# A change to a kernel

A Trainium2 kernel in Tile. Each change is traced through the code before it is run; then its result is given, and at the end why.

## The inputs

From the reference program:

~~~python
D_MODEL = 1024
BATCH = 1
SEQ = 2048
DEPTH = 1
CHUNK = 64
N_MIXERS = 2
N_POOL_LAYERS = (DEPTH + N_MIXERS - 1) // N_MIXERS
N_GLA_LAYERS = DEPTH // N_MIXERS
POOL_WIDTH = D_MODEL
POOL_WINDOWS = (2, 4, 8, 16)
POOL_GROUPS = len(POOL_WINDOWS)
POOL_GROUP_DIM = POOL_WIDTH // POOL_GROUPS
GLA_HEADS = 4
GLA_KEY_WIDTH = D_MODEL // 2
GLA_VALUE_WIDTH = D_MODEL
GLA_HEAD_K = GLA_KEY_WIDTH // GLA_HEADS
GLA_HEAD_V = GLA_VALUE_WIDTH // GLA_HEADS
GLA_GATE_RANK = 16
GLA_GATE_NORMALIZER = 16.0
GLA_IN_WIDTH = 2 * GLA_KEY_WIDTH + 2 * GLA_VALUE_WIDTH + GLA_GATE_RANK
RMS_EPS = 1e-6
GRID_W = 64
NA_W = D_MODEL // 2
NA_HEAD_DIM = 64
NA_HEADS = NA_W // NA_HEAD_DIM
NA_KH = 8
NA_KW = 16
ML_W = D_MODEL // 2
ML_HEADS = 4
ML_HEAD_DIM = ML_W // ML_HEADS
MIX_W = NA_W + ML_W
ML_CHUNK = 64
CONV_W = 5
EPS = 1e-6
IN_SPLITS = (NA_W,) * 4 + (ML_W,) * 5 + (ML_HEADS,) * 4
IN_W = 4 * NA_W + 5 * ML_W + 4 * ML_HEADS
_drawn_inputs = setup_inputs
def setup_inputs(seed=0):
    out = dict(first_inputs(seed))
    for name, value in second_inputs(seed + 1).items():
        if name != "x":
            out[name + "_2"] = value
    return out
def setup_inputs(seed=0):
    import zlib
    import numpy as np
    out = dict(_drawn_inputs(seed))
    spreads = {}
    factors = {'norm_w': 3.917,
     'pool_group_b': 5.295,
     'final_norm_w': 2.858,
     'b_ada_2': 4.042,
     'norm_w_2': 2.854,
     'conv_b_2': 64.0,
     'rpb_2': 8.0,
     'ml_norm_w_2': 3.64}
    for name, (base, spread) in spreads.items():
        noise = np.random.default_rng([zlib.crc32(name.encode()), seed]).standard_normal(out[name].shape)
        drawn = base * np.exp(spread * noise) if base else spread * noise
        out[name] = __import__('jax').numpy.asarray(drawn.astype(out[name].dtype))
    for name, factor in factors.items():
        out[name] = (out[name] * factor).astype(out[name].dtype)
    return out
~~~

## The kernel

This version passes the check below. Parts that the changes do not touch are left out, as marked.

~~~python
from contextlib import ExitStack, contextmanager
import numpy as np
import concourse.bass as bass
from concourse import mybir
F32 = mybir.dt.float32
F32R = mybir.dt.float32r
I32 = mybir.dt.int32
AF = mybir.ActivationFunctionType
ALU = mybir.AluOpType
PSUM = bass.MemoryType.PSUM
DRAM = bass.MemoryType.DRAM
T = 2048
D = 1024
HT = 1024
NEG = -1.0e30
EPS = 1e-6
EMC = 4.0 * float(np.sqrt(128.0))
V_NW, V_GB, V_PS, V_FW, V_NW2, V_FN2 = 0, 8, 16, 24, 32, 40
V_BADA = 48
V_BIN = 72
V_CW = 96
V_CB = 136
V_MLN = 144
NV = 148
C_ID, C_MF, C_MB = 0, 128, 256
NCST = 384
C_CORR, C_CM = 0, 64
NCS2 = C_CM + 80
CM_COLS = ([i * 128 for i in range(8)] + [1536 + i * 128 for i in range(4)]
           + [2048 + i * 128 for i in range(8)] + [4096 + i * 128 for i in range(4)])
CMQ, CMK, CMZ, CMM, CMY = 0, 4, 8, 12, 20
ORD = (6, 7, 4, 5, 2, 3, 0, 1)
ZO = (0, 1, 2, 3, 4, 5, 6, 7)
NA2 = [("c", CMK), ("c", CMQ), ("c", CMK + 1), ("c", CMQ + 1), ("c", CMK + 2), ("c", CMQ + 2), ("c", CMK + 3), ("c", CMQ + 3), ("t", 0), ("t", 1)]
ML2 = [("c", CMM), ("t", 3), ("t", 2)] + [("c", CMM + i) for i in range(1, 8)]
PRJ = NA2 + ML2 + [("t", 4), ("t", 5)]
NAO = [(2, 0), (3, 0), (2, 1), (3, 1), (2, 2), (3, 2), (2, 3), (3, 3), (1, 0), (1, 1), (1, 2), (1, 3)]
MLO = [x for m in range(8) for x in ((0, 7 + m), (1, m))] + [(0, 15), (1, 8)]
LATE = 10
VL = 8
YN = (2, 2, 3, 4, 4, 5, 5, 5)
KR0 = (0, 4, 12, 20)
NKR = (12, 16, 16, 12)
KC0 = (0, 8, 24, 40)
KCW = (24, 32, 32, 24)
CC = (0, 1, 1, 2)
CCW = (24, 32, 24)
def body(nc, tc, a, out):
    ctx = ExitStack()
    def pool(name, **k):
        return ctx.enter_context(tc.tile_pool(name=name, **k))
    cp = pool("const", bufs=1)
    wp = pool("wts", bufs=2)
    dp = pool("dram", bufs=1, space=DRAM)
    pacc = pool("pacc", bufs=2, space=PSUM)
    pps = pool("pps", bufs=1, space=PSUM)
    def acc():
        return pacc.tile([128, 512], F32, name="acc", tag="acc")
    @contextmanager
    def prio(base):
        old = tc.cur_priority
        tc.cur_priority = base
        yield
        tc.cur_priority = old
    def ps(tag="mn"):
        return pps.tile([128, 512], F32, name="ps", tag=tag, bufs={"ms": 1, "mn": 2, "ns": 1, "nt": 1, "no": 1}[tag])
    vec = cp.tile([128, NV], F32, name="vec")
    nc.sync.dma_start(vec, a["vec"])
    cst = cp.tile([128, NCST], F32, name="cst")
    ident = cst[:, C_ID:C_ID + 128]
    ones = cp.tile([128, 128], F32, name="ones")
    nc.vector.memset(ones, 1.0)
    qb = cp.tile([128, 4], F32, name="qb")
    nc.vector.tensor_scalar(out=qb, in0=vec[:, V_BIN:V_BIN + 4], scalar1=0.125, scalar2=None, op0=ALU.mult)
    def col(c, n=1):
        return vec[:, c:c + n]
    d_wp = [dp.tile([128, 8, 128], F32, name=f"d_wp{j}") for j in range(8)]
    d_h = [[dp.tile([128, HT], F32, name=f"d_h{n}_{x}") for x in range(2)] for n in range(8)]
    d_q = [dp.tile([128, 4, 2, 512], F32, name=f"d_q{i}") for i in range(4)]
    d_k = [dp.tile([2, 2, 64, T], F32, name=f"d_k{i}") for i in range(4)]
    d_z = [[dp.tile([128, HT], F32, name=f"d_z{i}_{x}") for x in range(2)] for i in range(8)]
    d_ml = dp.tile([8, 128, T], F32, name="d_ml")
    d_nv = dp.tile([T, 1024], F32, name="d_nv")
    d_mv = dp.tile([T, 512], F32, name="d_mv")
    d_mo = dp.tile([T, 512], F32, name="d_mo")
    d_r = [dp.tile([128, T], F32, name=f"d_r{i}") for i in range(4)]
    d_rm = [dp.tile([4, 128, HT], F32, name=f"d_rm{x}") for x in range(2)]
    d_h1 = [dp.tile([128, 512], F32, name=f"d_h1_{c}") for c in range(16)]
    d_u = dp.tile([128, 128], F32, name="d_u")
    d_f = [dp.tile([128, HT], F32, name=f"d_f{n}") for n in range(8)]
    d_h2 = [dp.tile([128, HT], F32, name=f"d_h2_{k}") for k in range(8)]
    d_dc = dp.tile([2, 128, 1], F32, name="d_dc")
    d_ti = [dp.tile([8, 16, 23, CCW[x]], F32, name=f"d_ti{x}") for x in range(3)]
    d_tf = [dp.tile([8, 16, 15, CCW[x]], F32, name=f"d_tf{x}") for x in range(3)]
    mod = cp.tile([128, 24], F32, name="mod")
    cs = cp.tile([128, 8], F32, name="cs")
    def split(hi, lo, src, scale=None):
        if scale is None:
            nc.scalar.copy(hi, src)
            nc.vector.tensor_tensor(out=lo, in0=src, in1=hi.bitcast(F32), op=ALU.subtract)
        else:
            nc.scalar.activation(out=hi, in_=src, func=AF.Copy, scale=scale)
            nc.vector.scalar_tensor_tensor(out=lo, in0=src, scalar=scale, in1=hi.bitcast(F32), op0=ALU.mult,
                                           op1=ALU.subtract)
    def load_w(src, width=128, kparts=8, scale=None):
        kp = 4 if width == 128 else 2
        pieces = []
        for k0 in range(0, kparts, kp):
            raw = wp.tile([128, 544], F32, name="wraw", tag="wraw", bufs=2)[:, 0:kp * width]
            nc.sync.dma_start(raw, src[:, k0 * width:(k0 + kp) * width])
            w = wp.tile([128, 2, 544], F32R, name="whl", tag="whl", bufs=4)
            split(w[:, 0, 0:kp * width], w[:, 1, 0:kp * width], raw, scale)
            pieces.append(w)
        return lambda x, k: pieces[k // kp][:, x, (k % kp) * width:(k % kp) * width + width]
    def proj_ko(w, xs, tag=None, ks=range(8)):
        ps_ = [ps(t) for t in tag] if tag else [acc(), acc()]
        for k in ks:
            for b in range(2):
                s = slice(b * 512, b * 512 + 512)
                nc.tensor.matmul(ps_[b], w(0, k), xs[k][:, 0, s], start=(k == ks[0]), stop=False)
                nc.tensor.matmul(ps_[b], w(0, k), xs[k][:, 1, s], start=False, stop=False)
                nc.tensor.matmul(ps_[b], w(1, k), xs[k][:, 0, s], start=False, stop=(k == ks[-1]))
        return [(ps_[b], slice(b * 512, b * 512 + 512)) for b in range(2)]
    def proj_cm(w, xs, tag=None):
        for b in range(2):
            p = ps(tag) if tag else acc()
            s = slice(b * 512, b * 512 + 512)
            for k in range(8):
                nc.tensor.matmul(p, w(0, k), xs[k][:, 0, s], start=(k == 0), stop=False)
                nc.tensor.matmul(p, w(0, k), xs[k][:, 1, s], start=False, stop=False)
                nc.tensor.matmul(p, w(1, k), xs[k][:, 0, s], start=False, stop=(k == 7))
            yield p, s
    def rsqrt(pool_, v, shape, tag, last=None):
        y = pool_.tile(shape, F32, name=tag + "y", tag=tag + "y")
        t = pool_.tile(shape, F32, name=tag + "t", tag=tag + "t")
        yi = y.bitcast(I32)
        nc.vector.tensor_scalar(out=yi, in0=v.bitcast(I32), scalar1=1, scalar2=None, op0=ALU.logical_shift_right)
        nc.vector.tensor_scalar(out=yi, in0=yi, scalar1=-1.0, scalar2=float(0x5F3759DF), op0=ALU.mult, op1=ALU.add)
        for it in range(3):
            nc.vector.scalar_tensor_tensor(out=t, in0=y, scalar=-0.5, in1=y, op0=ALU.mult, op1=ALU.mult)
            nc.vector.tensor_tensor(out=t, in0=t, in1=v, op=ALU.mult)
            nc.vector.scalar_tensor_tensor(out=last if (last is not None and it == 2) else y, in0=t, scalar=1.5,
                                           in1=y, op0=ALU.add, op1=ALU.mult)
        return y if last is None else last
    def token_sums(*sq, n=8, tag="mn"):
        p = ps(tag) if tag else acc()
        for b in range(n):
            for x, q in enumerate(sq):
                nc.tensor.matmul(p[:, b:b + 1], q[:, b * 128:b * 128 + 128], ones[:, 0:1], start=(x == 0),
                                 stop=(x == len(sq) - 1))
        return p[:, 0:n]
    def bcast(r, dst, n=8, tag="mn"):
        nc.vector.tensor_tensor(out=dst.rearrange("p (b t) -> p b t", t=128), in0=ident[:, None, :].to_broadcast([128, n, 128]),
                                in1=r[:, :, None].to_broadcast([128, n, 128]), op=ALU.mult)
        for b0 in range(0, n, 4):
            p = ps(tag) if tag else acc()
            for b in range(4):
                nc.tensor.matmul(p[:, b * 128:b * 128 + 128], ones, dst[:, (b0 + b) * 128:(b0 + b) * 128 + 128],
                                 start=True, stop=True)
            nc.scalar.copy(dst[:, b0 * 128:b0 * 128 + 512], p)
    def fold(g, upool, whole=False):
        us = []
        if whole:
            u = upool(F32)
            g_ = bigt(512)
            for c in range(2):
                nc.sync.dma_start(u[:, c], a["uT"][g * 2 + c])
                nc.sync.dma_start(g_[:, c * 256:c * 256 + 256], a["gw"][g * 2 + c])
            todo = [(u[:, c], g_[:, c * 256:c * 256 + 256]) for c in range(2)]
        else:
            for c in range(2):
                raw = bigt()
                nc.sync.dma_start(raw, a["uT"][g * 2 + c])
                u = upool()
                split(u[:, 0], u[:, 1], raw)
                us.append(u)
            raw = bigt(512)
            for c in range(2):
                nc.sync.dma_start(raw[:, c * 256:c * 256 + 256], a["gw"][g * 2 + c])
            gw = bigt().bitcast(F32R).rearrange("p (x c n) -> p x c n", x=2, c=2)
            split(gw[:, 0].rearrange("p c n -> p (c n)"), gw[:, 1].rearrange("p c n -> p (c n)"), raw)
            todo = [(us[c][:, x], gw[:, y, c]) for c in range(2) for x, y in ((0, 0), (0, 1), (1, 0))]
        st = [bigt().rearrange("p (k n) -> p k n", n=256) for _ in range(2)]
        for k2 in range(4):
            p = ps("mn")
            for kk in range(2):
                k = k2 * 2 + kk
# ... lines 188 to 194 left out
    def ada_start(ct):
        nc.sync.dma_start(ct, bass.AP(tensor=a["c"].tensor, offset=0, ap=[[0, 128], [1, D]]))
        nc.scalar.activation(out=ct, in_=ct, func=AF.Silu)
    def ada_rows(j, ct, w):
        nc.sync.dma_start(w, a["wada"][j])
        nc.vector.tensor_tensor_reduce(out=w, in0=w, in1=ct, scale=1.0, scalar=0.0, op0=ALU.mult,
                                       op1=ALU.add, accum_out=mod[:, j:j + 1])
    def ada_end():
        nc.vector.tensor_tensor(out=mod, in0=mod, in1=col(V_BADA, 24), op=ALU.add)
        nc.vector.scalar_tensor_tensor(out=cs, in0=mod[:, 8:16], scalar=1.0, in1=col(V_NW2, 8), op0=ALU.add, op1=ALU.mult)
        nc.vector.tensor_tensor(out=cs, in0=cs, in1=col(V_FW, 8), op=ALU.mult)
    def tables(x, tb, cs2):
        if True:
            W = CCW[x]
# ... lines 209 to 223 left out
    def act_tile(dt=F32R):
        return ap.tile([128, 2, HT], dt, name="act", tag="act")
    def bigt(n=HT):
        return big.tile([128, HT + 16], F32, name="big", tag="big")[:, 0:n]
    tc.cur_priority = 1000000
    r1c = [cp.tile([128, 8], F32, name=f"r1c{x}") for x in range(2)]
    rrc = [cp.tile([128, 8], F32, name=f"rrc{x}") for x in range(2)]
    def h2_half(hf, rrb=None):
        hs = []
        for k in range(8):
            x = act_tile()
            if hf == 1:
                h = x[:, 1].bitcast(F32)
                nc.sync.dma_start(h, d_h2[k])
                nc.scalar.copy(x[:, 0], h)
                (nc.gpsimd if k % 4 == 3 else nc.vector).tensor_tensor(out=x[:, 1], in0=h, in1=x[:, 0].bitcast(F32),
                                                                       op=ALU.subtract)
# ... lines 241 to 250 left out
            else:
                nc.scalar.activation(out=h, in_=h, func=AF.Identity, bias=sh)
                nc.scalar.copy(x[:, 0], h)
                nc.gpsimd.tensor_tensor(out=x[:, 1], in0=h, in1=x[:, 0].bitcast(F32), op=ALU.subtract)
            hs.append(x)
        return hs
    def h2_early(k, rrb):
        h = bigt()
        nc.sync.dma_start(h, d_h[k][1])
        nc.vector.scalar_tensor_tensor(out=h, in0=h, scalar=cs[:, k:k + 1], in1=rrb, op0=ALU.mult, op1=ALU.mult)
        nc.scalar.activation(out=h, in_=h, func=AF.Identity, bias=mod[:, k:k + 1])
        nc.sync.dma_start(d_h2[k], h)
    with tc.tile_pool(name="b1y", bufs=8) as yp, tc.tile_pool(name="b1", bufs=1) as bp:
        halo = bp.tile([128, 8, 16], F32, name="halo")
        nc.vector.memset(halo, 0.0)
        cs2 = bp.tile([128, NCS2], F32, name="cs2")
        def x_tiles(hf):
            xs = []
            sums = [bp.tile([128, HT], F32, name="ssq", tag="ssq"), bp.tile([128, HT], F32, name="ssq2", tag="sg")][:2 - hf]
            for k in range(8):
                x = act_tile()
                if hf == 0:
                    raw = yp.tile([128, 2, HT], F32, name="xraw", tag="y")
# ... lines 274 to 292 left out
        def x_norm(sums):
            p = token_sums(*sums)
            v = bp.tile([128, 8], F32, name="v8", tag="v8")
            nc.vector.tensor_scalar(out=v, in0=p, scalar1=1.0 / D, scalar2=EPS, op0=ALU.mult, op1=ALU.add)
            r = rsqrt(bp, v, [128, 8], "rs8")
            rbc = bp.tile([128, HT], F32, name="rbc", tag="rbc")
            bcast(r, rbc)
            return rbc
        def h_norm(hf, ss1, ss2):
            p = token_sums(ss1)
            v = bp.tile([128, 8], F32, name="v8", tag="v8")
# ... lines 304 to 307 left out
            v = bp.tile([128, 8], F32, name="v8", tag="v8")
# ... lines 309 to 313 left out
        def gate(hf, i, xs, rbc, pr=None):
            sg = bp.tile([128, HT], F32, name="sg", tag="sg" if hf == 1 or i % 2 == 0 else "ssq")
            for p, s in pr or proj_cm(load_w(a["wgate"][ORD[i]]), xs):
                nc.vector.tensor_tensor(out=sg[:, s], in0=p, in1=rbc[:, s], op=ALU.mult)
            nc.scalar.activation(out=sg, in_=sg, func=AF.Silu)
            return sg
        def pooled(hf, j, xs, rbc, sg):
            g = j // 2
            w = load_w(d_wp[j].rearrange("p a b -> p (a b)"))
            zt = bp.tile([128, 16 + HT], F32, name="zt", tag="zt", bufs=2)
# ... lines 324 to 330 left out
            for i in range(g + 1):
                c0 = 16 - (win - (2 << i))
                s = bp.tile([128, 16 + HT], F32, name="wsum", tag="wsum", bufs=2)
# ... lines 334 to 343 left out
            y = yp.tile([128, 2, HT], F32R, name="y", tag="y")
# ... lines 345 to 348 left out
        def h_chunk(hf, n, ys, ss1, ss2):
            xr = bp.tile([128, 16 + HT], F32, name="xr", tag="zt", bufs=2)[:, 0:HT]
            nc.sync.dma_start(xr, a["xT"][n][:, hf * HT:hf * HT + HT])
            w = load_w(a["wpo"][n])
            h = bp.tile([128, 16 + HT], F32, name="h", tag="wsum", bufs=2)[:, 0:HT]
            for p, s in proj_ko(w, ys, ks=ORD) if n == 0 else proj_cm(w, ys):
                nc.vector.tensor_tensor(out=h[:, s], in0=p, in1=xr[:, s], op=ALU.add)
            nc.sync.dma_start(d_h[n][hf], h)
# ... lines 357 to 362 left out
        def upool(dt=F32R):
            return yp.tile([128, 2, HT], dt, name="u", tag="y")
        p = ps("no")
        for _ in range(10):
            nc.tensor.matmul(p[:, 0:128], ones, ones, start=True, stop=True)
        w0 = load_w(a["wgate"][ORD[0]])
        xs, sums = x_tiles(0)
        nc.sync.dma_start(cst, a["cst"])
        nc.sync.dma_start(cs2, a["cst2"])
        pr0 = proj_ko(w0, xs, ("ns", "nt"))
        fold(3, upool, True)
        with prio(999000):
            rbc = x_norm(sums)
# ... lines 376 to 386 left out
        ss1 = bp.tile([128, HT], F32, name="ss1", tag="ss1")
        ss2 = bp.tile([128, HT], F32, name="ss2", tag="sg")
# ... lines 389 to 395 left out
        for i, j in enumerate(ORD):
            if i == 0:
                ct = bp.tile([128, HT], F32, name="ct", tag="ssq")
# ... lines 399 to 406 left out
        rrb = bp.tile([128, HT], F32, name="rrb", tag="sg")
        bcast(rrc[0], rrb)
        ss1 = bp.tile([128, HT], F32, name="ss1", tag="ss1")
        ss2 = bp.tile([128, HT], F32, name="ss2", tag="rbc")
# ... lines 411 to 416 left out
    def hrt(n=HT):
        return hrp.tile([128, HT], F32, name="hr", tag="hr")[:, 0:n]
    mix = ExitStack()
    one = mix.enter_context(tc.tile_pool(name="one", bufs=1, side="right"))
    mlp = mix.enter_context(tc.tile_pool(name="ml", bufs=2, side="right"))
    nam = ExitStack()
    nap1 = nam.enter_context(tc.tile_pool(name="na", bufs=2))
    carry = one.tile([128, 8, 4], F32, name="carry")
    nc.vector.memset(carry, 0.0)
    gt = one.tile([128, 2, 128], F32, name="gt")
    nc.gpsimd.memset(gt, 0.0)
    def cm_chunk(hf, hs, i, proj=proj_cm):
        b = col(V_BIN + i)
        pr = proj(load_w(a["wcm"][i], scale=0.125 if i < CMK else None), hs)
        t0 = hf * HT
        if i < CMZ:
            parts = [bigt().bitcast(F32R) for _ in range(2)]
# ... lines 434 to 449 left out
            for x in range(2):
# ... lines 451 to 453 left out
                else:
                    nc.sync.dma_start(d_k[i - CMK][:, x, :, t0:t0 + HT], t)
        elif i < CMM or i >= CMY:
            j = i - CMZ if i < CMM else 4 + i - CMY
            if hf == 1:
                r = hrt()
                nc.sync.dma_start(r, d_r[j][:, t0:t0 + HT] if j < 4 else d_rm[hf][j - 4])
            st = hrt() if hf == 1 and j == ZO[-1] else bigt()
            th = bigt()
# ... lines 463 to 472 left out
        else:
# ... lines 474 to 494 left out
            nc.vector.scalar_tensor_tensor(out=y, in0=u[:, 0:no], scalar=1.0, in1=y, op0=ALU.add, op1=ALU.mult)
            t0 = 0 if hf == 0 else HT - 2
            nc.sync.dma_start(d_ml[j][:, t0:t0 + no], y)
    TMOFF = (0, 256, 512, 768, 1040, 1296)
    def tm_chunk(hf, hs, i):
        wd = 272 if i == 3 else 256
        ws = [load_w(a[f"wtm{i}"][kh], wd, 4) for kh in range(2)]
        bb = one.tile([128, 272], F32, name="btm", tag="btm", bufs=1)
        nc.sync.dma_start(bb[:, 0:wd], bass.AP(tensor=a["btm"].tensor, offset=TMOFF[i], ap=[[0, 128], [1, wd]]))
        for tb2 in range(4):
# ... lines 505 to 522 left out
            for u in range(2):
                p = pu[u]
                if i == 3:
                    nc.vector.tensor_tensor(out=st[:, u], in0=p[:, 0:256], in1=bb[:, 0:256], op=ALU.add)
                    c = hf * 8 + tb2 * 2 + u
                    for dr in range(2):
# ... lines 529 to 534 left out
                        nc.vector.tensor_tensor(out=dst, in0=src, in1=bs, op=ALU.add)
            t0 = hf * HT + tb2 * 256
            if i < 2:
                sp = bigt().bitcast(F32R).rearrange("p (u h x c) -> p (u h) x c", u=2, h=4, x=2)
                sv = st.rearrange("p u (h c) -> p (u h) c", h=4)
                nc.scalar.copy(sp[:, :, 0], sv)
                nc.vector.tensor_tensor(out=sp[:, :, 1], in0=sv, in1=sp[:, :, 0].bitcast(F32), op=ALU.subtract)
                nc.sync.dma_start(d_nv[t0:t0 + 256, i * 512:i * 512 + 512].rearrange("(u p) c -> p u c", p=128),
                                  sp.bitcast(F32).rearrange("p (u h) x c -> p u (h x c)", u=2))
                continue
            if i >= 4:
                nc.scalar.activation(out=st, in_=st, func=AF.Tanh, scale=0.5)
            d = (d_nv, d_mv, d_mo)[i // 2]
            nc.sync.dma_start(d[t0:t0 + 256, (i % 2) * 256:(i % 2) * 256 + 256].rearrange("(u p) c -> p u c", p=128), st)
    def na_pair(rb, hp, nap, nb, stag):
        nr = NKR[rb]
# ... lines 551 to 554 left out
        for hh in range(2):
            kt = nap.tile([128, 1024], F32, name="kt", tag="kt", bufs=nb["kt"])
            src = d_k[hp][hh].rearrange("x c t -> (x c) t")
            nc.sync.dma_start(kt[:, 0:nk], src[:, kr0 * 64:kr0 * 64 + nk])
            kt = kt.bitcast(F32R)
            qt = nap.tile([128, 2, 4, 8, 16], F32, name="qt", tag="qt", bufs=nb["qt"])
            src = d_q[hp][hh * 64:hh * 64 + 64, rb]
            nc.sync.dma_start(qt.rearrange("p x b r c -> p (x b r c)"),
                              bass.AP(tensor=src.tensor, offset=src.offset, ap=[[0, 2], [4096, 64], [1, 1024]]))
            qt = qt.bitcast(F32R)
            kts.append(kt)
            qs.append(qt)
        ot = nap.tile([128, 8, 64], F32, name="ot", tag="ot", bufs=1)
        for cb in range(4):
            W = KCW[cb]
# ... lines 570 to 572 left out
            vt = nap.tile([128, 4, 256], F32, name="vt", tag="vt", bufs=nb["vt"])
# ... lines 574 to 578 left out
            if cb % 2 == 0:
                o = ps("no")
            for hh in range(2):
                h = 2 * hp + hh
                bt = nap.tile([128, 512], F32, name="bt", tag="bt", bufs=nb["bt"])
# ... lines 584 to 587 left out
                else:
# ... lines 589 to 594 left out
                    nc.sync.dma_start(bt[e1:e1 + 64, k0 * W:(k0 + 8) * W], src)
                kt, qt = kts[hh], qs[hh]
                s = ps(stag)
                kv = kt[:, 0:nk].rearrange("p (r c) -> p r c", c=64)[:, :, KC0[cb]:KC0[cb] + W]
                for x in range(2):
                    nc.tensor.matmul(s[:, 0:n], qt[:, x, cb].rearrange("p a b -> p (a b)"), kv,
                                     start=(x == 0), stop=(x == 1))
                pt = bt
                sm = nap.tile([128, 4], F32, name="sm", tag="sm", bufs=4)
# ... lines 604 to 608 left out
                nc.gpsimd.tensor_scalar(out=pt[:, 0:n], in0=pt[:, 0:n], scalar1=sm[:, 3:4], scalar2=0.0,
                                        op0=ALU.mult, op1=ALU.add)
                tp = ps("nt")
                tr = nap.tile([128, 512], F32, name="tr", tag="tr", bufs=1)
                tt = nap.tile([128, 2, 4, 128], F32R, name="tt", tag="tt", bufs=nb["tt"])
                for g in range(ng):
                    nc.tensor.transpose(tp[0:kk, g * 128:g * 128 + 128], pt[:, g * kk:g * kk + kk], ident)
                tr = tr[0:kk, 0:ng * 128]
                hi, lo = [tt[0:kk, x, 0:ng].rearrange("p a b -> p (a b)") for x in range(2)]
                nc.scalar.copy(tr, tp[0:kk, 0:ng * 128])
                nc.vector.tensor_copy(hi, tr)
                nc.gpsimd.tensor_tensor(out=lo, in0=tr, in1=hi.bitcast(F32), op=ALU.subtract)
# ... lines 621 to 624 left out
                                     start=(i == 0), stop=(i == 2 * ng - 1))
            if cb % 2 == 1:
                for hh in range(2):
                    for b_ in range(2):
                        ov, ow = [bass.AP(tensor=t.tensor, offset=t.offset + 127, ap=[list(t.ap[0]), [-16, 8], [-1, 16]])
                                  for t in (o[x:x + 64, hh * 256 + b_ * 128:hh * 256 + b_ * 128 + 128] for x in (0, 64))]
                        od = ot[hh * 64:hh * 64 + 64, :, cb * 16 - 16 + b_ * 16:cb * 16 + b_ * 16]
                        nc.scalar.copy(od, ow)
                        nc.vector.tensor_tensor(out=od, in0=ov, in1=od, op=ALU.add)
        nc.sync.dma_start(d_r[hp][:, rb * 512:rb * 512 + 512], ot.rearrange("p a b -> p (a b)"))
    cols = [one.tile([128, 128], F32, name=f"gcol{i}") for i in range(3)]
    dec = one.tile([128, 2, 128], F32, name="dec")
    Cst = [one.tile([128, 4, 129], F32, name=f"C{dr}") for dr in range(2)]
    v1 = [one.tile([128, 4, 129], F32, name=f"v1_{dr}") for dr in range(2)]
    for dr in range(2):
        nc.gpsimd.memset(v1[dr][:, :, 128:129], 1.0)
        nc.gpsimd.memset(Cst[dr], 0.0)
    def ml_gates():
        if True:
            room = [mlp.tile([128, HT], F32, name="mlg", tag=t, bufs=2) for t in ("mqk", "ui", "ui")]
            used = [0]
            def t_(n, w=128, p_=128):
                k, o = divmod(used[0], HT)
                if o + w > HT:
                    k, o = k + 1, 0
                used[0] = k * HT + o + w
                return room[k][0:p_, o:o + w]
            ig, fg = t_("ig"), t_("fg")
            for x, dst in ((0, ig), (1, fg)):
                p = ps("mn")
                nc.tensor.transpose(p[:, 0:128], gt[:, x], ident)
                nc.vector.tensor_copy(dst[0:64], p[0:64, 0:128])
                rv = p[64:128, 0:128]
                rv = bass.AP(tensor=rv.tensor, offset=rv.offset + 127, ap=[list(rv.ap[0]), [-1, 128]])
                nc.vector.tensor_copy(dst[64:128], rv)
            ab = t_("ab")
            nc.vector.scalar_tensor_tensor(out=ab, in0=fg, scalar=-1.0, in1=fg, op0=ALU.mult, op1=ALU.max)
            nc.scalar.activation(out=ab, in_=ab, func=AF.Exp, scale=-1.0)
            nc.scalar.activation(out=ab, in_=ab, func=AF.Ln, bias=1.0)
            nc.vector.scalar_tensor_tensor(out=fg, in0=fg, scalar=0.0, in1=ab, op0=ALU.min, op1=ALU.subtract)
            b = t_("b")
            nc.vector.tensor_tensor_scan(out=b, data0=ones, data1=fg, initial=0.0, op0=ALU.mult, op1=ALU.add)
            g = t_("g")
            nc.vector.tensor_tensor(out=g, in0=ig, in1=b, op=ALU.subtract)
            cm = t_("cm")
            nc.vector.tensor_tensor_scan(out=cm, data0=g, data1=g, initial=3 * NEG, op0=ALU.max, op1=ALU.max)
            pr = ps("mn")
            nc.tensor.matmul(pr[0:1, 0:128], cm[:, 127:128], ident, start=True, stop=True)
            nc.tensor.matmul(pr[0:1, 128:256], b[:, 127:128], ident, start=True, stop=True)
            row = t_("row", 256, 1)
            nc.vector.tensor_copy(row, pr[0:1, 0:256])
            mrow = t_("mrow", 8 * 17, 1)
            nc.vector.memset(mrow, 0.0)
            for x in range(8):
                nc.vector.tensor_tensor_scan(out=mrow[:, x * 17 + 1:x * 17 + 17], data0=row[:, x * 16:x * 16 + 16],
                                             data1=row[:, 128 + x * 16:128 + x * 16 + 16], initial=0.0,
                                             op0=ALU.max, op1=ALU.add)
            mp = t_("mp", 128, 1)
            nc.vector.tensor_copy(mp.rearrange("p (x c) -> p x c", c=16),
                                  mrow.rearrange("p (x c) -> p x c", c=17)[:, :, 0:16])
            pm = ps("mn")
            nc.tensor.matmul(pm[:, 0:1], mp, ones[0:1, 0:1], start=True, stop=True)
            mc = t_("mc", 4)
            nc.vector.tensor_copy(mc[:, 0:1], pm[:, 0:1])
            u = t_("u")
            nc.vector.tensor_scalar(out=u, in0=cm, scalar1=mc[:, 0:1], scalar2=None, op0=ALU.max)
            nc.vector.tensor_scalar(out=mc[:, 1:2], in0=u[:, 127:128], scalar1=-1.0, scalar2=None, op0=ALU.mult)
            nc.scalar.activation(out=mc[:, 2:3], in_=mc[:, 0:1], func=AF.Exp, bias=mc[:, 1:2])
            def rev(ap_):
                return bass.AP(tensor=ap_.tensor, offset=ap_.offset + 127, ap=[list(ap_.ap[0]), [-1, 128]])
            def nat(dst, fn):
                fn(dst[0:64], lambda t: t[0:64])
                fn(rev(dst[64:128]), lambda t: t[64:128])
            nu, q_ = t_("nu"), [t_("qg"), t_("qw"), t_("qe")]
            nat(nu, lambda d, s: nc.vector.tensor_scalar(out=d, in0=s(u), scalar1=-1.0, scalar2=None, op0=ALU.mult))
            nat(q_[0], lambda d, s: nc.vector.tensor_copy(d, s(g)))
            nat(q_[1], lambda d, s: nc.scalar.activation(out=d, in_=s(g), func=AF.Exp, bias=s(mc)[:, 1:2]))
            nc.vector.tensor_tensor(out=b, in0=b, in1=u, op=ALU.add)
            nat(q_[2], lambda d, s: nc.scalar.activation(out=d, in_=s(b), func=AF.Exp, scale=-1.0))
            nc.vector.tensor_scalar(out=q_[2], in0=q_[2], scalar1=EMC, scalar2=None, op0=ALU.mult)
            for x in range(3):
                p = ps("mn")
                nc.tensor.transpose(p[:, 0:128], q_[x], ident)
                nc.vector.tensor_copy(cols[x], p[:, 0:128])
            nc.sync.dma_start(d_u, nu)
            nc.sync.dma_start(d_dc[0], mc[:, 2:3])
            nc.sync.dma_start(d_dc[1], mc[:, 0:1])
            nc.sync.dma_start(dec, bass.AP(tensor=d_dc[:].tensor, offset=d_dc[:].offset, ap=[[0, 128], [1, 256]]))
    seen = set()
    def ml_step(dr, c, i, late=False):
        t0 = c * 128
        def rid(h):
            return dr * 64 + h * 16 + i
        qk = mlp.tile([128, 8, 128], F32, name="mqk", tag="mqk", bufs=2)
        nc.sync.dma_start(qk, d_ml[:, :, t0:t0 + 128].rearrange("j p t -> p j t"))
        q, k = qk[:, 0:4], qk[:, 4:8]
        v = v1[i % 2] if dr == 1 and i > VL else v1[dr]
        nc.sync.dma_start(v[:, :, 0:128], d_mv[t0:t0 + 128].rearrange("p (h e) -> p h e", h=4))
        ui = mlp.tile([128, 2, 4, 128], F32, name="ui", tag="ui", bufs=2)
        ub, ib = ui[:, 0], ui[:, 1]
        nc.sync.dma_start(ub, bass.AP(tensor=d_u[:].tensor, offset=d_u[:].offset + rid(0) * 128,
                                      ap=[[0, 128], [16 * 128, 4], [1, 128]]))
        mk = cst[:, C_MF:C_MF + 128] if dr == 0 else cst[:, C_MB:C_MB + 128]
        for h in range(4):
            nc.scalar.activation(out=ib[:, h], in_=ub[:, h], func=AF.Exp, bias=dec[:, 1, rid(h):rid(h) + 1])
        nc.gpsimd.tensor_tensor(out=ib, in0=q, in1=ib, op=ALU.mult)
        nc.gpsimd.tensor_tensor(out=ub, in0=ub, in1=mk[:, None, :].to_broadcast([128, 4, 128]), op=ALU.add)
        for h in range(4):
            nc.scalar.activation(out=ub[:, h], in_=ub[:, h], func=AF.Exp, bias=cols[0][:, rid(h):rid(h) + 1])
        s = ps("ns" if late else "ms")
        kt = ps("nt" if late else "ms")
        for h in range(4):
            nc.tensor.matmul(s[:, h * 128:h * 128 + 128], k[:, h], q[:, h], start=True, stop=True)
        for h in range(4):
            nc.tensor.transpose(kt[:, h * 128:h * 128 + 128], k[:, h], ident)
        pp = ub
        nc.vector.tensor_tensor(out=pp, in0=s.rearrange("p (h t) -> p h t", h=4), in1=ub, op=ALU.mult)
        ks = mlp.tile([128, 4, 128], F32, name="ks", tag="ks", bufs=2)
        nc.scalar.copy(ks.rearrange("p a b -> p (a b)"), kt)
        wv = mlp.tile([128, 4, 129], F32, name="wv", tag="wv", bufs=2)
        for h in range(4):
            nc.gpsimd.tensor_scalar(out=wv[:, h], in0=v[:, h], scalar1=cols[1][:, rid(h):rid(h) + 1], scalar2=0.0,
                                    op0=ALU.mult, op1=ALU.add)
        nm = [ps("mn"), ps("mn")]
        for h in range(4):
            o = nm[h // 2][:, (h % 2) * 129:(h % 2) * 129 + 129]
            nc.tensor.matmul(o, pp[:, h], v[:, h], start=True, stop=False)
            nc.tensor.matmul(o, ib[:, h], Cst[dr][:, h], start=False, stop=True)
        if i < 15:
            for hp in range(2):
                up = ps(("no", "ns")[hp] if late else "mn")
                for hh in range(2):
                    h = 2 * hp + hh
                    o = up[:, hh * 129:hh * 129 + 129]
                    nc.tensor.matmul(o, ks[:, h], wv[:, h], start=True, stop=True)
                for hh in range(2):
                    h = 2 * hp + hh
                    nc.vector.scalar_tensor_tensor(out=Cst[dr][:, h], in0=Cst[dr][:, h],
                                                   scalar=dec[:, 0, rid(h):rid(h) + 1], in1=up[:, hh * 129:hh * 129 + 129],
                                                   op0=ALU.mult, op1=ALU.add)
        d2 = mlp.tile([128, 4], F32, name="d2", tag="d2", bufs=2)
        for hp in range(2):
            nc.scalar.activation(out=d2[:, 2 * hp:2 * hp + 2],
                                 in_=nm[hp][:, 0:258].rearrange("p (h e) -> p h e", e=129)[:, :, 128], func=AF.Abs)
        em = cols[2][:, rid(0):rid(3) + 1]
        em = bass.AP(tensor=em.tensor, offset=em.offset, ap=[list(em.ap[0]), [16, 4]])
        nc.vector.tensor_tensor(out=d2, in0=d2, in1=em, op=ALU.max)
        nc.vector.reciprocal(d2, d2)
        hs = mlp.tile([128, 512], F32, name="hs", tag="hs", bufs=3)
        first = c not in seen
        seen.add(c)
        if not first:
            nc.sync.dma_start(hs, d_h1[c])
        for h in range(4):
            o = nm[h // 2][:, (h % 2) * 129:(h % 2) * 129 + 128]
            hv = slice(h * 128, h * 128 + 128)
            if first:
                nc.scalar.activation(out=hs[:, hv], in_=o, func=AF.Copy, scale=d2[:, h:h + 1])
            else:
                nc.vector.scalar_tensor_tensor(out=hs[:, hv], in0=o, scalar=d2[:, h:h + 1], in1=hs[:, hv],
                                               op0=ALU.mult, op1=ALU.add)
        if first:
            nc.sync.dma_start(d_h1[c], hs)
            return None
        return lambda: ml_finish(c, hs)
    def ml_finish(c, hs):
        t0 = c * 128
        og = mlp.tile([128, 512], F32, name="og", tag="og", bufs=2)
        nc.sync.dma_start(og, d_mo[t0:t0 + 128])
        nc.vector.scalar_tensor_tensor(out=hs, in0=og, scalar=1.0, in1=hs, op0=ALU.add, op1=ALU.mult)
        mv = one.tile([128, 4, 2], F32, name="mv", tag="mv", bufs=2)
        hv = hs.rearrange("p (h e) -> p h e", e=128)
        for x in range(4):
            stt = one.tile([128, 6], F32, name="bst", tag="bst", bufs=4)
            nc.vector.bn_stats(out=stt, in_=hv[:, x])
            nc.vector.bn_aggr(out=mv[:, x], in_=stt)
        vr = one.tile([128, 4], F32, name="vr", tag="vr", bufs=2)
        nc.vector.tensor_scalar(out=vr, in0=mv[:, :, 1], scalar1=0.25, scalar2=EPS, op0=ALU.mult, op1=ALU.add)
        r = rsqrt(one, vr, [128, 4], "lnr")
        mr = one.tile([128, 4], F32, name="mr", tag="mr", bufs=2)
        nc.vector.scalar_tensor_tensor(out=mr, in0=mv[:, :, 0], scalar=-1.0, in1=r, op0=ALU.mult, op1=ALU.mult)
        for x in range(4):
            nc.scalar.activation(out=hv[:, x], in_=hv[:, x], func=AF.Identity, scale=r[:, x:x + 1], bias=mr[:, x:x + 1])
        p = ps("ms")
        for x in range(4):
            nc.tensor.transpose(p[:, x * 128:x * 128 + 128], hv[:, x], ident)
        nc.scalar.copy(og, p)
        nc.sync.dma_start(d_rm[c // 8][:, :, t0 % HT:t0 % HT + 128].rearrange("h e t -> e h t"),
                          og.rearrange("p (h t) -> p h t", h=4))
    def y_half1(last):
        ys = {}
        for k in ZO:
            y = act_tile()
            raw = last
            if k != ZO[-1]:
                raw = y[:, 1].bitcast(F32)
                nc.sync.dma_start(raw, d_z[k][1])
            f = 1.0 if k < 4 else 0.25
            nc.scalar.activation(out=y[:, 0], in_=raw, func=AF.Copy, scale=f)
            nc.vector.scalar_tensor_tensor(out=y[:, 1], in0=raw, scalar=f, in1=y[:, 0].bitcast(F32),
                                           op0=ALU.mult, op1=ALU.subtract)
            ys[k] = y
        return ys
    def y_tile0(k, y):
        z, r = y[:, 0].bitcast(F32), y[:, 1].bitcast(F32)
        nc.sync.dma_start(r, d_r[k][:, 0:HT] if k < 4 else d_rm[0][k - 4])
        nc.sync.dma_start(z, d_z[k][0])
        sc = 0.5 if k < 4 else col(V_MLN + k - 4)
        f = 1.0 if k < 4 else 0.25
        p = yrt()
        nc.vector.scalar_tensor_tensor(out=p, in0=r, scalar=sc, in1=z, op0=ALU.mult, op1=ALU.mult)
        nc.scalar.activation(out=y[:, 0], in_=p, func=AF.Copy, scale=f)
        nc.vector.scalar_tensor_tensor(out=y[:, 1], in0=p, scalar=f, in1=y[:, 0].bitcast(F32), op0=ALU.mult,
                                       op1=ALU.subtract)
    def out_half(hf, ys, then):
        r1b = bigt()
        bcast(r1c[hf], r1b, tag=None)
        ss = bigt()
        for n in range(8):
            f = hrt()
            nc.sync.dma_start(f, d_h[n][hf])
            nc.vector.scalar_tensor_tensor(out=f, in0=f, scalar=col(V_FW + n), in1=r1b, op0=ALU.mult, op1=ALU.mult)
            w = load_w(a["wout"][n])
            for p, s in proj_ko(w, ys, ks=ZO) if n == 0 else proj_cm(w, ys):
                nc.vector.scalar_tensor_tensor(out=f[:, s], in0=p, scalar=mod[:, 16 + n:17 + n], in1=f[:, s],
                                               op0=ALU.mult, op1=ALU.add)
            then(n, f)
            nc.sync.dma_start(d_f[n], f)
            if n == 0:
                nc.scalar.activation(out=ss, in_=f, func=AF.Square)
            else:
                nc.scalar.activation(out=f, in_=f, func=AF.Square)
                nc.gpsimd.tensor_tensor(out=ss, in0=ss, in1=f, op=ALU.add)
        return ss
    def out_norm(hf, ss, at):
        p = token_sums(ss)
        v = yrp.tile([128, 8], F32, name="fv8", tag="fv8", bufs=1)
        nc.vector.tensor_scalar(out=v, in0=p, scalar1=1.0 / D, scalar2=EPS, op0=ALU.mult, op1=ALU.add)
        r = rsqrt(yrp, v, [128, 8], "frs")
        rb_ = bigt()
        bcast(r, rb_)
        for n in range(8):
            with prio(at[n]):
                f = yrt()
                nc.sync.dma_start(f, d_f[n])
# ... lines 870 to 874 left out
        at = []
# ... lines 876 to 896 left out
    def block_norm(hf, b, sums, fin, at=None):
        s = slice(b * 512, b * 512 + 512)
        p = token_sums(*sums, n=4)
        v = yrp.tile([128, 4], F32, name="bv4", tag="bv4", bufs=1)
# ... lines 901 to 904 left out
        for n in range(8):
# ... lines 906 to 909 left out
            nc.sync.dma_start(out[n][:, hf * HT + b * 512:hf * HT + b * 512 + 512], f)
    def p2_ml(hf, hs, first):
        for i in range(CMM, CMY):
            cm_chunk(hf, hs, i, proj_ko if first and i == CMM else proj_cm)
            if i == CMM:
                tm_chunk(hf, hs, 3)
                tm_chunk(hf, hs, 2)
    def p2_na(hf, hs, hps, first=False):
        for hp in hps:
            cm_chunk(hf, hs, CMK + hp, proj_ko if first and hp == 0 else proj_cm)
            cm_chunk(hf, hs, CMQ + hp)
        tm_chunk(hf, hs, hps[0] // 2)
    def p2_o(hf, hs):
        tm_chunk(hf, hs, 4)
        tm_chunk(hf, hs, 5)
    def p2_z(hf, hs):
        for j in ZO:
            if hf == 0:
                h2_early(j, rrb)
            r = cm_chunk(hf, hs, CMZ + j if j < 4 else CMY + j - 4, proj_ko if j == ZO[-1] else proj_cm)
        return r
    nb1 = dict(kt=3, qt=2, vt=2, bt=4, tt=2)
    def na(base, pairs):
        with prio(base):
            for rb, hp in pairs:
                na_pair(rb, hp, nap1, nb1, "ns")
    late = []
    def ml(base, steps):
        with prio(base):
            for dr, i in steps:
                f = ml_step(dr, i if dr == 0 else 15 - i, i, dr == 1 and i >= LATE)
                if late:
                    late.pop()()
                if f:
                    late.append(f)
    with prio(2000000):
        p2_ml(0, hs0, True)
    with prio(1840000):
        rrb = hrt()
# ... lines 949 to 951 left out
    ml(1900000, [(0, i) for i in range(7)])
# ... lines 953 to 974 left out
    ml(2500000, [(1, i) for i in range(9, 16)])
    with prio(2550000):
        late.pop()()
    nam.close()
    y2a = pool("y2a", bufs=5)
# ... lines 980 to 982 left out
    def yrt(n=HT):
        return yrp.tile([128, HT], F32, name="yr", tag="yr")[:, 0:n]
    ys0 = [(y2a if k < 5 else y2b).tile([128, 2, HT], F32R, name="y2", tag="y2") for k in range(8)]
    def y0_part(n, f):
        for k in range(8):
            if YN[k] == n:
                nc.scalar.copy(ys0[k][:, :, 0], f[:, 0:2])
                y_tile0(k, ys0[k])
    with prio(3700000):
# ... lines 992 to 1000 left out
        sums, at = out_block(0, 0, ys0, r1b, ft)
# ... lines 1002 to 1004 left out
        sums1, at = out_block(0, 1, ys0, r1b, ft)
# ... lines 1006 to 1010 left out
def lay(inp):
# ... lines 1012 to 1015 left out
    W = f("pool_in_w")[0]
# ... lines 1017 to 1061 left out
def kernel(**inputs):
    import concourse.bacc as _bacc
    import concourse.tile as _tile
    from concourse.bass_utils import run_bass_kernel_spmd as _run
    nc = _bacc.Bacc("TRN2", target_bir_lowering=False, num_devices=1)
    arrays = lay(inputs)
    a = {k: nc.dram_tensor(k, v.shape, F32, kind="ExternalInput").ap() for k, v in arrays.items()}
    out = nc.dram_tensor("outT", (8, 128, T), F32, kind="ExternalOutput").ap()
    with _tile.TileContext(nc, schedule_with_timeline_sim=True) as tc:
        body(nc, tc, a, out)
    r = _run(nc, [arrays], core_ids=[0])
    return np.ascontiguousarray(np.asarray(r.results[0]["outT"]).reshape(D, T).T)[None]
~~~

## The check

Each version is built for the chip and then run in the instruction-level simulator with its race detector on. The run must end, and the outputs must be finite and agree with the reference within bounds. A version can fail by a data race, a semaphore race, a deadlock, NaN or inf, wrong values, a read of memory that it has not written, or a refusal by the build. The simulator fills memory that was never written with NaN and refuses most reads of bytes that still belong to an earlier tile. Tile gives a tile its slot at its first write; tiles of one tag take their slots in the order in which the code first writes them, while other ready work may be reordered; a deadlock over slots is found when the kernel is built.

## Change 1, to the kernel above

~~~diff
--- before.py
+++ after.py
@@ -86,6 +86,8 @@
     d_r = [dp.tile([128, T], F32, name=f"d_r{i}") for i in range(4)]
     d_rm = [dp.tile([4, 128, HT], F32, name=f"d_rm{x}") for x in range(2)]
     d_h1 = [dp.tile([128, 512], F32, name=f"d_h1_{c}") for c in range(16)]
+    d_sc = [dp.tile([128, 512], F32, name=f"d_sc{c}") for c in range(16)]
+    d_kt = [dp.tile([128, 512], F32, name=f"d_kt{c}") for c in range(16)]
     d_u = dp.tile([128, 128], F32, name="d_u")
     d_f = [dp.tile([128, HT], F32, name=f"d_f{n}") for n in range(8)]
     d_h2 = [dp.tile([128, HT], F32, name=f"d_h2_{k}") for k in range(8)]
@@ -716,8 +718,17 @@
         def rid(h):
             return dr * 64 + h * 16 + i
         qk = mlp.tile([128, 8, 128], F32, name="mqk", tag="mqk", bufs=2)
-        nc.sync.dma_start(qk, d_ml[:, :, t0:t0 + 128].rearrange("j p t -> p j t"))
         q, k = qk[:, 0:4], qk[:, 4:8]
+        ks = mlp.tile([128, 4, 128], F32, name="ks", tag="ks", bufs=2)
+        first = c not in seen
+        seen.add(c)
+        if first:
+            nc.sync.dma_start(qk, d_ml[:, :, t0:t0 + 128].rearrange("j p t -> p j t"))
+        else:
+            nc.sync.dma_start(q, d_ml[0:4, :, t0:t0 + 128].rearrange("j p t -> p j t"))
+            nc.sync.dma_start(k.rearrange("p a b -> p (a b)"), d_sc[c])
+            if i < 15:
+                nc.sync.dma_start(ks.rearrange("p a b -> p (a b)"), d_kt[c])
         v = v1[i % 2] if dr == 1 and i > VL else v1[dr]
         nc.sync.dma_start(v[:, :, 0:128], d_mv[t0:t0 + 128].rearrange("p (h e) -> p h e", h=4))
         ui = mlp.tile([128, 2, 4, 128], F32, name="ui", tag="ui", bufs=2)
@@ -731,16 +742,19 @@
         nc.gpsimd.tensor_tensor(out=ub, in0=ub, in1=mk[:, None, :].to_broadcast([128, 4, 128]), op=ALU.add)
         for h in range(4):
             nc.scalar.activation(out=ub[:, h], in_=ub[:, h], func=AF.Exp, bias=cols[0][:, rid(h):rid(h) + 1])
-        s = ps("ns" if late else "ms")
-        kt = ps("nt" if late else "ms")
-        for h in range(4):
-            nc.tensor.matmul(s[:, h * 128:h * 128 + 128], k[:, h], q[:, h], start=True, stop=True)
-        for h in range(4):
-            nc.tensor.transpose(kt[:, h * 128:h * 128 + 128], k[:, h], ident)
+        if first:
+            s = ps("ms")
+            kt = ps("ms")
+            for h in range(4):
+                nc.tensor.matmul(s[:, h * 128:h * 128 + 128], k[:, h], q[:, h], start=True, stop=True)
+            for h in range(4):
+                nc.tensor.transpose(kt[:, h * 128:h * 128 + 128], k[:, h], ident)
+            nc.scalar.copy(k.rearrange("p a b -> p (a b)"), s)
+            nc.scalar.copy(ks.rearrange("p a b -> p (a b)"), kt)
+            nc.sync.dma_start(d_sc[c], k.rearrange("p a b -> p (a b)"))
+            nc.sync.dma_start(d_kt[c], ks.rearrange("p a b -> p (a b)"))
         pp = ub
-        nc.vector.tensor_tensor(out=pp, in0=s.rearrange("p (h t) -> p h t", h=4), in1=ub, op=ALU.mult)
-        ks = mlp.tile([128, 4, 128], F32, name="ks", tag="ks", bufs=2)
-        nc.scalar.copy(ks.rearrange("p a b -> p (a b)"), kt)
+        nc.vector.tensor_tensor(out=pp, in0=k, in1=ub, op=ALU.mult)
         wv = mlp.tile([128, 4, 129], F32, name="wv", tag="wv", bufs=2)
         for h in range(4):
             nc.gpsimd.tensor_scalar(out=wv[:, h], in0=v[:, h], scalar1=cols[1][:, rid(h):rid(h) + 1], scalar2=0.0,
@@ -771,8 +785,6 @@
         nc.vector.tensor_tensor(out=d2, in0=d2, in1=em, op=ALU.max)
         nc.vector.reciprocal(d2, d2)
         hs = mlp.tile([128, 512], F32, name="hs", tag="hs", bufs=3)
-        first = c not in seen
-        seen.add(c)
         if not first:
             nc.sync.dma_start(hs, d_h1[c])
         for h in range(4):
~~~

### Trace

1. The diff in order.
 - Hunk 1: new DRAM tiles `d_sc[c]` and `d_kt[c]`, 16 each, [128, 512] fp32, in `dp` (bufs=1, one name per tile).
 - Hunk 2, top of `ml_step`: `ks` (tag "ks", bufs=2) and `first`/`seen` move up. The load of `qk` (tag "mqk", bufs=2) splits. A first visit loads all 8 blocks from `d_ml`; a second visit loads `q` from `d_ml[0:4]`, the `k` half from `d_sc[c]`, and `ks` from `d_kt[c]` if `i < 15`.
 - Hunk 3: `s` and `kt` (PSUM, tag "ms") and their 4 matmuls and 4 transposes run only if `first`. New ScalarE copies put `s` into the `k` half and `kt` into `ks`, and two stores follow. `pp` now reads `k` from SBUF. The "ns"/"nt" choice for `s` and `kt` goes.
 - Hunk 4: the old position of `first`/`seen` is removed.

2. Hunk 1, space and names. Each tile is 128·512·4 = 262144 bytes, so 32 of them are 8 MiB of DRAM, small against 24 GiB of HBM per core pair. The names `d_sc0`..`d_sc15` and `d_kt0`..`d_kt15` clash with nothing printed. This closes.

3. Hunk 2, who writes `d_sc[c]` before it is read? Printed calls include `ml(1900000, [(0, i) for i in range(7)])`, which visits c = 0..6 with dr 0, and `ml(2500000, [(1, i) for i in range(9, 16)])`, which visits c = 15-i = 6..0 with dr 1. For c = 6 the first visit is (0, 6) and the second is (1, 9). The middle calls are left out, but `seen` itself guarantees that a non-first visit follows a traced first visit, and that visit stores both tiles under the same names. Tile tracks the DRAM tile's write then read. Order closes.

4. Does a second visit need different values? `s[:, h]` is `k[:, h].T @ q[:, h]`, with no dr in it; mask and decay enter through `ub`. `kt` is a transpose of `k` alone. Both depend only on the chunk c, so a stored copy serves either direction. In the last step, (1, 15), `ks` is never written, and its only reader is the matmul under `if i < 15`. The values close.

5. Shapes and engines. `k` is `qk[:, 4:8]`, 4·128 adjacent elements per partition, so "p a b -> p (a b)" is a [128, 512] view. `s` is [128, 512] fp32, one 2 KiB bank. ScalarE may read PSUM and write SBUF. `pp` on VectorE has both inputs in SBUF, starting at partition 0. The write lands on `ub`, as before, element on element. Every operand is legal.

6. Removed choice: does a late step still need "ns"/"nt" for `s`? Late means dr 1 and i >= 10, so c <= 5, and (0, 0)..(0, 6) have already put those chunks in `seen`. Such a step skips the block. The `up` tiles keep their own tags. Nothing is lost here.

7. First visit, hunk 3, the first trip (dr, c, i) = (0, 0, 0). The order traced is:
 - M: `nc.tensor.matmul(s[:, h * 128:h * 128 + 128], k[:, h], q[:, h], ...)`, h = 0..3, writes `s`.
 - X: `nc.tensor.transpose(kt[:, h * 128:h * 128 + 128], k[:, h], ident)`, h = 0..3, writes `kt` and reads `k`.
 - A: `nc.scalar.copy(k.rearrange("p a b -> p (a b)"), s)` reads `s` and writes all of `k`.
 - B: `nc.scalar.copy(ks..., kt)`.
 The pool gives `{"ms": 1, ...}[tag]`, so `s` and `kt` are two tiles over one slot.

8. How did the earlier code get through with one slot? There `s` was read by the VectorE product `out=pp, in0=s..., in1=ub`. That instruction needs M and the finished `ub`, and it writes only `ub`. It needs nothing from X. So M runs, the product reads `s`, `s` is released, X takes the slot, and the copy into `ks` follows. The product stands after X in the text, but other ready work may be reordered, so it may go ahead of X. No cycle.

9. Can A go ahead of X in the same way? A writes `k`, i.e. `qk[:, 4:8]`. X reads `k[:, h]` for h = 0..3, precisely those bytes, and was traced first. That is a write after a read, so A must follow all four transposes. If A went first, X would transpose scores instead of keys, and the tracking of accesses forbids it.

10. Can X run before A? X is the first write of `kt`, so `kt` takes its "ms" slot there. The slot belongs to `s` until every accessor of `s` has finished, and its accessors are M and A. So X waits for A through the slot, and A waits for X through the bytes of `k`.
 - X(h=0) needs the release of `s`.
 - The release of `s` needs A.
 - A needs X(h=0..3).
 That is a closed cycle.

11. Does anything break it? A second "ms" buffer would, but the map gives 1, and both calls are `ps("ms")`. Could `kt` take the slot before `s`? M is the first write of `s` and is traced earlier; tiles of one tag are first written in code order. Even with `kt` first, it would hold the slot until B, an order that the rule excludes. Is `k` in A another buffer? No: `q, k = qk[:, 0:4], qk[:, 4:8]` names the same tile throughout. Can priority help? `prio` changes only the choice among ready work, and neither A nor X ever becomes ready. The cycle stands.

12. Which trips meet it? Every trip with `first` true. The first, (0, 0), always is, since `seen` starts empty. Middle trips such as (0, 6) are the same, and the last, (1, 15) with c = 0, skips the block. One trip is enough.

13. Remaining places, briefly. `pp` reads `k` after A, and `d_sc[c]` is stored from `k` after A; both are ordered by the tile's tracking. `ks` on a first visit is written by B before the store to `d_kt[c]` and before the update matmul. `hs` still loads `d_h1[c]` only if not first. None of these adds a fault.

14. Weighing. The caching idea gives the right values, and the new DRAM traffic is ordered. The copy of `s` over the keys, with `kt` queued for the single "ms" slot, is a cycle that holds on every schedule and on the first `ml_step`. It should be met while the slots are scheduled at build time, before any simulation. The forecast is a deadlock over the "ms" slot.

Verdict before the run: it deadlocks (chance of passing: 3 in 100).

### Result

The version deadlocked.

~~~text
DeadlockException: Deadlock detected!
Tile ui_5674 (needed by I-5675, InstDMACopy from kernel.py::736) is waiting for a slot of tag 'ui' (without tag= or offset=, a tile's tag is its name) of pool 'ml' (bufs=2); all of that tag's slots are held by ui_5540, ui_5607.
Tile mqk_5670 (needed by I-5672, InstDMACopy from kernel.py::726) is waiting for a slot of tag 'mqk' (without tag= or offset=, a tile's tag is its name) of pool 'ml' (bufs=2); all of that tag's slots are held by mqk_5536, mqk_5603.
Tile ps_5553 (needed by I-5558, InstMatmult from kernel.py::751) is waiting for a slot of tag 'ms' of pool 'pps' (bufs=1); all of that tag's slots are held by ps_5552.
Tile og_15013 (needed by I-15014, InstDMACopy from kernel.py::805) is waiting for a slot of tag 'og' (without tag= or offset=, a tile's tag is its name) of pool 'ml' (bufs=2); all of that tag's slots are held by og_14815, og_14914.
Tile whl_18152 (needed by I-18153, InstTensorCopy from kernel.py::101) is waiting for a slot of tag 'whl' (without tag= or offset=, a tile's tag is its name) of pool 'wts' (bufs=4); all of that tag's slots are held by whl_18017, whl_18022, whl_18084, whl_18089.
Tile wraw_18232 (needed by I-18233, InstDMACopy from kernel.py::112) is waiting for a slot of tag 'wraw' (without tag= or offset=, a tile's tag is its name) of pool 'wts' (bufs=2); all of that tag's slots are held by wraw_18150, wraw_18155.
If the tiles on a line above must be live at the same time, raise bufs= for their tag or give some of them another tag.
  line 1082, in kernel: with _tile.TileContext(nc, schedule_with_timeline_sim=True) as tc:
~~~

## Trying a fix

Step 10 of the trace found this cycle. In the "ms" line, ps_5553 is `kt`, I-5558 its first transpose, and ps_5552 is `s`, held for the copy over `k`. The repair must empty `kt` into `ks` before `s` takes the slot.

~~~diff
--- before.py
+++ after.py
@@ -744,12 +744,12 @@
             nc.scalar.activation(out=ub[:, h], in_=ub[:, h], func=AF.Exp, bias=cols[0][:, rid(h):rid(h) + 1])
         if first:
-            s = ps("ms")
             kt = ps("ms")
             for h in range(4):
+                nc.tensor.transpose(kt[:, h * 128:h * 128 + 128], k[:, h], ident)
+            nc.scalar.copy(ks.rearrange("p a b -> p (a b)"), kt)
+            s = ps("ms")
+            for h in range(4):
                 nc.tensor.matmul(s[:, h * 128:h * 128 + 128], k[:, h], q[:, h], start=True, stop=True)
-            for h in range(4):
-                nc.tensor.transpose(kt[:, h * 128:h * 128 + 128], k[:, h], ident)
             nc.scalar.copy(k.rearrange("p a b -> p (a b)"), s)
-            nc.scalar.copy(ks.rearrange("p a b -> p (a b)"), kt)
             nc.sync.dma_start(d_sc[c], k.rearrange("p a b -> p (a b)"))
             nc.sync.dma_start(d_kt[c], ks.rearrange("p a b -> p (a b)"))
~~~

Now `kt` takes the slot first and its only reader writes `ks`, not `k`. Its release lets the matmuls fill `s`, and the overwrite of `k` waits only for reads that can run. The scores now also wait for a free `ks` slot, which depends on earlier steps alone. No tile is added. The remaining risk is a second fault hidden behind the deadlock, such as the unused `ks` of a last step or an order in a left-out call; it appears small. Chance of passing: 87 in 100.

The patched version passed the check.

The run confirms that the new order builds and gives right values in the check; the patched version was not run on a chip. The patch cures the fault and keeps the caching. It gives up filling `s` ahead of the transposes: the score matmuls now follow the copy into `ks`. The try says that the repair must empty `kt` first, but that is not the only repair: scores copied to a tile other than `k`, with `pp` and the store reading that tile, would also break the cycle.

## Why change 1 failed

The deciding rule: a slot passes to the next tile only after the last use of the tile that holds it, and no such use may wait, directly or through others, for an instruction that writes the next tile. The cycle comes from `"ms": 1`, from the copy of `s` being written over `k`, which the transposes read, and from Tile's slot at the first write with write-after-read tracking. Before the change the reader of `s` wrote only `ub`, so it could run ahead of the transposes and free the slot.

On a chip. The build stops while the instructions are being ordered, so no program exists and nothing reaches a chip.

The trace in hindsight. The forecast was right. Steps 9 and 10 decided it and hold; step 8 correctly names what let the earlier code through. Step 1 errs in calling both ScalarE copies new: the copy of `kt` into `ks` was there before and is only moved, and the copy of `s` over `k` alone is new. The forecast does not rest on this.

Recounted: 128·512·4 = 262144 bytes, times 32 is 8 MiB; late steps have c = 15 - i, at most 5.

Steps 3 and 6 touch left-out calls of `ml` but rest on `seen` and the printed calls. Their doubts, and those of steps 4 and 5 on cached values and operands, are not settled by the deadlock; the patched version, which keeps those lines, settles them for the check.

To carry over. When a PSUM result is copied back over the operand it was computed from, list every earlier-traced reader of that operand and check whether any of them must wait, directly or through another instruction, for the PSUM slot that the copy is to free.
